# Padded SBUF slots and weight units, and four instruction orders for the three-term split matmuls, chosen per feed-forward block

A Trainium2 kernel in Tile, reviewed for correctness before it was run.

## The reference

~~~python
import math
import jax, jax.numpy as jnp
from jax import lax
import numpy as np
D_MODEL = 1024
BATCH = 1
SEQ = 512
DEPTH = 2
N_A_LAYERS = DEPTH // 2
N_B_LAYERS = DEPTH - N_A_LAYERS
D_FF = 256 * ((8 * D_MODEL // 3 + 255) // 256)
CONV_WIDTH = 3
HEAD_DIM = 64
N_HEADS = D_MODEL // (2 * HEAD_DIM)
Q_BLOCK = 128
EPS = 1e-6
LAMBDA_STD = 0.1
kernel_name = "yoco_shortconv_diffattn_macaron"
def rms_norm(x, g):
    xf = x.astype(jnp.float32)
    y = xf * lax.rsqrt(jnp.mean(xf * xf, axis=-1, keepdims=True) + EPS)
    return (y * g.astype(jnp.float32)).astype(x.dtype)
def swiglu(h, w_gate, w_up, w_down):
    return (jax.nn.silu(h @ w_gate) * (h @ w_up)) @ w_down
def short_conv_mixer(h, w_in, w_conv, w_out):
    gate_b, gate_c, u = jnp.split(h @ w_in, 3, axis=-1)
    z = lax.conv_general_dilated(
        gate_c * u, w_conv[:, None, :], window_strides=(1,),
        padding=[(CONV_WIDTH - 1, 0)], dimension_numbers=("NWC", "WIO", "NWC"),
        feature_group_count=D_MODEL)
    return (gate_b * z) @ w_out
def shared_kv(x, g_kv, w_kv):
    b, s, _ = x.shape
    k, v = jnp.split(rms_norm(x, g_kv) @ w_kv, 2, axis=-1)
    k = k.reshape(b, s, N_HEADS, 2, HEAD_DIM)
    v = v.reshape(b, s, N_HEADS, 2 * HEAD_DIM)
    return k, v
def diff_attention(h, k, v, w_q, lq1, lk1, lq2, lk2, g_subln, w_o, lambda_init):
    b, s, _ = h.shape
    q = (h @ w_q).reshape(b, s, N_HEADS, 2, HEAD_DIM) * (HEAD_DIM ** -0.5)
    f32 = jnp.float32
    lam = (jnp.exp(jnp.sum(lq1.astype(f32) * lk1.astype(f32)))
           - jnp.exp(jnp.sum(lq2.astype(f32) * lk2.astype(f32))) + lambda_init)
    n_blocks = s // Q_BLOCK
    q_blocks = jnp.moveaxis(q.reshape(b, n_blocks, Q_BLOCK, N_HEADS, 2, HEAD_DIM), 1, 0)
    key_pos = jnp.arange(s)
    def block(args):
        qb, i = args
        scores = jnp.einsum("bqhcd,bkhcd->bhcqk", qb, k).astype(f32)
        q_pos = i * Q_BLOCK + jnp.arange(Q_BLOCK)
        causal = key_pos[None, :] <= q_pos[:, None]
        p = jax.nn.softmax(jnp.where(causal, scores, -jnp.inf), axis=-1)
        a = p[:, :, 0] - lam * p[:, :, 1]
        return jnp.einsum("bhqk,bkhe->bqhe", a.astype(v.dtype), v)
    o = lax.map(block, (q_blocks, jnp.arange(n_blocks)))
    o = jnp.moveaxis(o, 0, 1).reshape(b, s, N_HEADS, 2 * HEAD_DIM)
    o = rms_norm(o, g_subln) * (1.0 - lambda_init)
    return o.reshape(b, s, D_MODEL) @ w_o
def setup_inputs(seed: int = 0) -> dict:
    key = jax.random.key(seed)
    ks = jax.random.split(key, 20)
    f32 = jnp.float32
    nrm = lambda k, shape, fan_in: jax.random.normal(k, shape, f32) * (fan_in ** -0.5)
    return {
        "x": jax.random.normal(ks[0], (BATCH, SEQ, D_MODEL), f32),
        "g_norm": 1.0 + 0.02 * jax.random.normal(ks[1], (DEPTH, 6, D_MODEL), f32),
        "w_ffn_gate": nrm(ks[2], (DEPTH, 2, D_MODEL, D_FF), D_MODEL),
        "w_ffn_up": nrm(ks[3], (DEPTH, 2, D_MODEL, D_FF), D_MODEL),
        "w_ffn_down": nrm(ks[4], (DEPTH, 2, D_FF, D_MODEL), D_FF),
        "w_conv_in": nrm(ks[5], (N_A_LAYERS, D_MODEL, 3 * D_MODEL), D_MODEL),
        "w_conv": nrm(ks[6], (N_A_LAYERS, CONV_WIDTH, D_MODEL), CONV_WIDTH),
        "w_conv_out": nrm(ks[7], (N_A_LAYERS, D_MODEL, D_MODEL), D_MODEL),
        "g_kv": 1.0 + 0.02 * jax.random.normal(ks[8], (D_MODEL,), f32),
        "w_kv": nrm(ks[9], (D_MODEL, 2 * D_MODEL), D_MODEL),
        "w_q": nrm(ks[10], (N_B_LAYERS, D_MODEL, D_MODEL), D_MODEL),
        "lambda_q1": LAMBDA_STD * jax.random.normal(ks[11], (N_B_LAYERS, HEAD_DIM), f32),
        "lambda_k1": LAMBDA_STD * jax.random.normal(ks[12], (N_B_LAYERS, HEAD_DIM), f32),
        "lambda_q2": LAMBDA_STD * jax.random.normal(ks[13], (N_B_LAYERS, HEAD_DIM), f32),
        "lambda_k2": LAMBDA_STD * jax.random.normal(ks[14], (N_B_LAYERS, HEAD_DIM), f32),
        "g_subln": 1.0 + 0.02 * jax.random.normal(ks[15], (N_B_LAYERS, 2 * HEAD_DIM), f32),
        "w_o": nrm(ks[16], (N_B_LAYERS, D_MODEL, D_MODEL), D_MODEL),
    }
def reference(x, g_norm, w_ffn_gate, w_ffn_up, w_ffn_down, w_conv_in, w_conv, w_conv_out,
              g_kv, w_kv, w_q, lambda_q1, lambda_k1, lambda_q2, lambda_k2, g_subln, w_o):
    k = v = None
    for layer in range(DEPTH):
        g = g_norm[layer]
        f = swiglu(rms_norm(x, g[0]), w_ffn_gate[layer, 0], w_ffn_up[layer, 0], w_ffn_down[layer, 0])
        x = x + 0.5 * rms_norm(f, g[1])
        h = rms_norm(x, g[2])
        if layer < N_A_LAYERS:
            m = short_conv_mixer(h, w_conv_in[layer], w_conv[layer], w_conv_out[layer])
        else:
            j = layer - N_A_LAYERS
            lambda_init = 0.8 - 0.6 * math.exp(-0.3 * layer)
            m = diff_attention(h, k, v, w_q[j], lambda_q1[j], lambda_k1[j], lambda_q2[j],
                               lambda_k2[j], g_subln[j], w_o[j], lambda_init)
        x = x + rms_norm(m, g[3])
        f = swiglu(rms_norm(x, g[4]), w_ffn_gate[layer, 1], w_ffn_up[layer, 1], w_ffn_down[layer, 1])
        x = x + 0.5 * rms_norm(f, g[5])
        if layer == N_A_LAYERS - 1:
            k, v = shared_kv(x, g_kv, w_kv)
    return x
_drawn_inputs = setup_inputs
def setup_inputs(seed=0):
    import zlib
    import numpy as np
    out = dict(_drawn_inputs(seed))
    spreads = {}
    factors = {'g_kv': 3.571, 'lambda_k2': 2.741, 'g_subln': 5.225}
    for name, (base, spread) in spreads.items():
        noise = np.random.default_rng([zlib.crc32(name.encode()), seed]).standard_normal(out[name].shape)
        drawn = base * np.exp(spread * noise) if base else spread * noise
        out[name] = __import__('jax').numpy.asarray(drawn.astype(out[name].dtype))
    for name, factor in factors.items():
        out[name] = (out[name] * factor).astype(out[name].dtype)
    return out
~~~

## The kernel before

This version passed the check below.

~~~python
import math
from contextlib import ExitStack
import concourse.bass as bass
import concourse.tile as tile
from concourse import mybir
from concourse.masks import make_identity
from concourse._compat import with_exitstack
F32 = mybir.dt.float32
F32R = mybir.dt.float32r
BF16 = mybir.dt.bfloat16
AF = mybir.ActivationFunctionType
ALU = mybir.AluOpType
AX = mybir.AxisListType
PSUM = bass.MemoryType.PSUM
P = 128
D = 1024
S = 512
FF = 2816
NK = D // P
NF = FF // P
NH = 8
HD = 64
EPS = 1e-6
CHUNKS = [(0, 7), (7, 14), (14, 22)]
LAST_CHUNKS = [(0, 8), (8, 16), (16, 22)]
HALVES = [(0, 256), (256, 512)]
FULL = (0, 512)
HEAD_PAIRS = 3
TAIL = 4
POST_FIRST = 4
WUNITS = 7
TEMPS = 4
HALF_TEMPS = 10
RAW = 2
LAMBDA_INIT = 0.8 - 0.6 * math.exp(-0.3 * 1)
MASKED = -3.0e38
@with_exitstack
def yoco_kernel(ctx: ExitStack, tc, i, out):
    nc = tc.nc
    const = ctx.enter_context(tc.tile_pool(name="const", bufs=1))
    xpool = ctx.enter_context(tc.tile_pool(name="xpool", bufs=1))
    apool = ctx.enter_context(tc.tile_pool(name="apool", bufs=5 * NK))
    mpool = ctx.enter_context(tc.tile_pool(name="mpool", bufs=1))
    wraw = ctx.enter_context(tc.tile_pool(name="wraw", bufs=RAW))
    wsp = ctx.enter_context(tc.tile_pool(name="wsp", bufs=WUNITS))
    tpool = ctx.enter_context(tc.tile_pool(name="tpool", bufs=1))
    small = ctx.enter_context(tc.tile_pool(name="small", bufs=4))
    rpool = ctx.enter_context(tc.tile_pool(name="rpool", bufs=1))
    def slot(dtype, name):
        return apool.tile([P, S], dtype, tag="a", name=name)
    def parts_of(name):
        return slot(F32R, name + "_hi"), slot(F32R, name + "_lo")
    def large(dtype, name):
        return mpool.tile([P, 4, 2 + S], dtype, tag="l", name=name, bufs=2)
    def temp(n=S, name="t"):
        if n <= S // 2:
            return tpool.tile([P, S // 2], F32, tag="th", name=name, bufs=HALF_TEMPS)[:, :n]
        return tpool.tile([P, S], F32, tag="t", name=name, bufs=TEMPS)[:, :n]
    ps = ctx.enter_context(tc.tile_pool(name="ps", bufs=6, space=PSUM))
    pst = ctx.enter_context(tc.tile_pool(name="pst", bufs=2, space=PSUM))
    nc.scalar.preload_act_table_set("abs_reciprocal_sqrt_and_small")
    halves = {}
    for n in (D, 2 * HD):
        halves[n] = const.tile([P, P], F32, name=f"half{n}")
        nc.vector.memset(halves[n], -0.5 / n)
    eps = const.tile([P, 1], F32, name="eps")
    nc.vector.memset(eps, EPS)
    gn = const.tile([P, 12, NK], F32, name="gn")
    nc.scalar.dma_start(gn, i["gn"])
    gkv = const.tile([P, NK], F32, name="gkv")
    nc.scalar.dma_start(gkv, i["gkv"])
    wcv = const.tile([P, NK, 3], F32, name="wcv")
    nc.scalar.dma_start(wcv, i["wcv"])
    gsub = const.tile([P, 1], F32, name="gsub")
    nc.scalar.dma_start(gsub, i["gsub"])
    x = xpool.tile([P, NK, S], F32, name="x")
    def load_x(k, n, t):
        nc.sync.dma_start(x[:, k : k + n, t[0] : t[1]], i["x"][:, k : k + n, t[0] : t[1]])
    half_g = const.tile([P, 12, NK], F32, name="half_g")
    nc.vector.tensor_scalar_mul(half_g, gn, 0.5)
    def pair_of_units(name):
        hi = wsp.tile([P, 1024], F32R, tag="whi", name=name + "hi")
        lo = wsp.tile([P, 1024], F32R, tag="wlo", name=name + "lo")
        return hi, lo
    def unit(src, n, pieces=1, between=lambda: None):
        raw = wraw.tile([P, 1024], F32, tag="raw", name="raw")
        hi, lo = pair_of_units("w")
        for j in range(pieces):
            if j > 0:
                between()
            z = slice(j * n // pieces, (j + 1) * n // pieces)
            nc.sync.dma_start(raw[:, z], src[:, z])
            nc.scalar.copy(hi[:, z], raw[:, z])
            nc.vector.tensor_tensor(lo[:, z], raw[:, z], hi.bitcast(F32)[:, z], op=ALU.subtract)
        return hi, lo
    def split(dst_hi, dst_lo, src, on_act=True):
        if on_act:
            nc.scalar.copy(dst_hi, src)
        else:
            nc.vector.tensor_copy(dst_hi, src)
        nc.vector.tensor_tensor(dst_lo, src, dst_hi.bitcast(F32), op=ALU.subtract)
    def products(acc, pairs, first=True, last=True):
        n = len(pairs)
        for j, (wh, wl, ah, al) in enumerate(pairs):
            nc.tensor.matmul(acc, wh, ah, start=first and j == 0, stop=False)
            nc.tensor.matmul(acc, wh, al, start=False, stop=False)
            nc.tensor.matmul(acc, wl, ah, start=False, stop=last and j == n - 1)
    def cols(u, k):
        return u[0][:, k * P : (k + 1) * P], u[1][:, k * P : (k + 1) * P]
    def sums(us, t):
        return [ps.tile([P, S], F32, tag="ps", name="acc")[:, : t[1] - t[0]] for _ in us]
    def projects(us, h, t, accs=None, ks=None, nk=None):
        accs = accs or sums(us, t)
        for k in ks or range(len(h)):
            hh, hl = h[k]
            for u, acc in zip(us, accs):
                pair = cols(u, k) + (hh[:, t[0] : t[1]], hl[:, t[0] : t[1]])
                products(acc, [pair], k == 0, k == (nk or len(h)) - 1)
        return accs
    def project(u, h, t):
        return projects([u], h, t)[0]
    def inv_rms(total, dst, n, by_log=False):
        y = temp(n, "n_y")
        if by_log:
            nc.scalar.activation(y, total, AF.Ln, bias=eps, scale=-2.0)
            nc.scalar.activation(y, y, AF.Exp, scale=-0.5)
        else:
            nc.scalar.activation(y, total, AF.Abs_reciprocal_sqrt, bias=eps, scale=-2.0)
        q = temp(n, "n_q")
        nc.scalar.square(q, y)
        nc.vector.scalar_tensor_tensor(q, total, -0.5 * EPS, q, op0=ALU.add, op1=ALU.mult)
        nc.vector.scalar_tensor_tensor(dst, q, 1.5, y, op0=ALU.add, op1=ALU.mult)
    def squares_of(accs, src, m):
        acc = accs[m % 2]
        if m < 2:
            nc.scalar.square(acc, src)
        else:
            sq = temp(src.shape[-1], "sq")
            nc.scalar.square(sq, src)
            nc.vector.tensor_tensor(acc, acc, sq, op=ALU.add)
    def total_of(accs, n, merge):
        tot = pst.tile([P, S], F32, tag="st", name="tot")[:, :n]
        if merge:
            nc.vector.tensor_tensor(accs[1], accs[0], accs[1], op=ALU.add)
            nc.tensor.matmul(tot, halves[D], accs[1], start=True, stop=True)
            return tot
        for j, acc in enumerate(accs):
            nc.tensor.matmul(tot, halves[D], acc, start=j == 0, stop=j == 1)
        return tot
    def new_h():
        return [parts_of("h") for _ in range(NK)]
    class Prenorm:
        def __init__(self, gi):
            self.gi, self.h = gi, new_h()
            self.r2 = rpool.tile([P, S], F32, tag="r2", name="r2")
        def hi(self, k, t):
            a, b = t
            nc.scalar.mul(self.h[k][0][:, a:b], x[:, k, a:b], gn[:, self.gi, k : k + 1])
        def lo(self, k, t):
            a, b = t
            hh, hl = self.h[k]
            nc.vector.scalar_tensor_tensor(
                hl[:, a:b],
                x[:, k, a:b],
                gn[:, self.gi, k : k + 1],
                hh.bitcast(F32)[:, a:b],
                op0=ALU.mult,
                op1=ALU.subtract,
            )
        def rest(self, t):
            a, b = t
            accs = [rpool.tile([P, S // 2], F32, tag=z, name=z) for z in ("xacc0", "xacc1")]
            for k in range(NK):
                squares_of(accs, x[:, k, a:b], k)
            inv_rms(total_of(accs, b - a, a > 0), self.r2[:, a:b], b - a)
    def post(f, r1, c, t, after, ks=range(NK)):
        a, b = t
        for k in ks:
            d = temp(b - a, "d")
            nc.vector.scalar_tensor_tensor(d, f[k][:, a:b], c[:, k : k + 1], r1, op0=ALU.mult, op1=ALU.mult)
            nc.vector.tensor_tensor(x[:, k, a:b], x[:, k, a:b], d, op=ALU.add)
            after.hi(k, t)
            if k > 0:
                after.lo(k - 1, t)
        if k == NK - 1:
            after.lo(k, t)
    idents = []
    def run(steps):
        for _ in steps:
            pass
    def closing(groups, c, after, then, step=2):
        f = [slot(F32, "f") if p is None else p for p in groups.parts]
        faccs = [rpool.tile([P, S], F32, tag=z, name=z) for z in ("facc0", "facc1")]
        def finish(ms, t):
            a, b = t
            for m, acc in zip(ms, groups(ms, t)):
                if groups.parts[m] is None:
                    nc.scalar.copy(f[m][:, a:b], acc)
                else:
                    nc.vector.tensor_tensor(f[m][:, a:b], f[m][:, a:b], acc, op=ALU.add)
                squares_of([z[:, a:b] for z in faccs], f[m][:, a:b], m)
        def rms(t):
            a, b = t
            for m in range(NK - TAIL, NK):
                finish([m], t)
            r1 = temp(b - a, "r1")
            inv_rms(total_of([z[:, a:b] for z in faccs], b - a, a == 0), r1, b - a)
            return r1
        for m in range(0, NK - TAIL, step):
            finish(range(m, m + step), FULL)
        one, two = HALVES
        post(f, rms(one), c, one, after)
        r1 = rms(two)
        ahead = then(one)
        next(ahead, None)
        after.rest(one)
        post(f, r1, c, two, after, range(POST_FIRST))
        next(ahead, None)
        post(f, r1, c, two, after, range(POST_FIRST, NK))
        run(ahead)
        after.rest(two)
        run(then(two))
    class Groups:
        def __init__(self, load, a, parts=None):
            self.load, self.a, self.units, self.begun = load, a, {}, {}
            self.parts = parts or [None] * NK
        def take(self, m):
            if m not in self.units:
                self.units[m] = self.load(m)
            return self.units[m]
        def __call__(self, ms, t):
            us = [self.take(m) for m in ms]
            if ms[0] in self.begun and t == FULL:
                return projects(us, self.a, t, *self.begun[ms[0]])
            return projects(us, self.a, t)
        def begin(self, m, ks):
            accs = self.begun[m][0] if m in self.begun else sums([m], FULL)
            projects([self.take(m)], self.a, FULL, accs, ks, NK)
            self.begun[m] = accs, range(ks[-1] + 1, NK)
    class ByTokens:
        def __init__(self, src):
            self.src = src
            self.f = {}
            self.x = {}
            for z in range(2):
                both = large(F32, "xt").rearrange("p a b -> p (a b)")
                for j in range(4):
                    self.x[2 * z + j // 2, j % 2] = both[:, j * S : (j + 1) * S]
        def load_g(self):
            self.g = [slot(F32, "g") for _ in range(2)]
            for z, half in enumerate(self.g):
                nc.scalar.dma_start(half, i["gtok"][:, z * S : (z + 1) * S].broadcast_to([P, S]))
                nc.vector.tensor_scalar_mul(half, half, 0.5)
        def turn(self, tt):
            for half in range(2):
                tr = pst.tile([P, S], F32, tag="st", name="xtr")
                for j in range(4):
                    nc.tensor.transpose(
                        tr[:, j * P : (j + 1) * P], x[:, 4 * half + j, tt * P : (tt + 1) * P], idents[0]
                    )
                nc.scalar.copy(self.x[tt, half], tr)
        def __call__(self, m0, m1, a, last):
            us = {}
            if last:
                self.load_g()
            order = [(tt, half) for half in range(2) for tt in range(S // P)]
            for tt, half in sorted(order) if last else order:
                if half not in us:
                    us[half] = [
                        unit(self.src[half][:, m * S : (m + 2) * S], 2 * S) for m in range(m0, m1, 2)
                    ]
                acc = ps.tile([P, S], F32, tag="ps", name="d_acc")
                for k in range(m1 - m0):
                    ah, al = (z[:, tt * P : (tt + 1) * P] for z in a[k])
                    wh, wl = (z[:, k % 2 * S : (k % 2 + 1) * S] for z in us[half][k // 2])
                    nc.tensor.matmul(acc, ah, wh, start=k == 0, stop=False)
                    nc.tensor.matmul(acc, al, wh, start=False, stop=False)
                    nc.tensor.matmul(acc, ah, wl, start=False, stop=k == m1 - m0 - 1)
                if m0 == 0:
                    self.f[tt, half] = slot(F32, "f")
                    nc.scalar.copy(self.f[tt, half], acc)
                else:
                    f = self.f[tt, half]
                    nc.vector.tensor_tensor(f, f, acc, op=ALU.add)
                if last:
                    self.finish(tt, half)
        def finish(self, tt, half):
            f = self.f[tt, half]
            if half == 0:
                self.sums = small.tile([P, 2], F32, tag="top", name="fsum")
            sq = slot(F32, "sq")
            nc.scalar.activation(sq, f, AF.Square, accum_out=self.sums[:, half : half + 1])
            nc.vector.tensor_tensor(self.scaled(tt, half), f, self.g[half], op=ALU.mult)
            if half == 0:
                return
            tot = small.tile([P, 1], F32, tag="nl", name="ftot")
            nc.vector.tensor_scalar(
                tot, self.sums[:, 0:1], self.sums[:, 1:2], -0.5 / D, op0=ALU.add, op1=ALU.mult
            )
            r = small.tile([P, 1], F32, tag="nl", name="fr")
            inv_rms(tot, r, 1)
            for z in range(2):
                y = self.scaled(tt, z)
                nc.vector.scalar_tensor_tensor(y, y, r, self.x[tt, z], op0=ALU.mult, op1=ALU.add)
                nc.sync.dma_start(out[tt][:, z * S : (z + 1) * S], y)
        def scaled(self, tt, half):
            if (tt, half, "s") not in self.f:
                self.f[tt, half, "s"] = slot(F32, "fg")
            return self.f[tt, half, "s"]
    def ffn(l, s, h, pn, extra=None):
        r2 = pn.r2
        parts = [None] * NK
        load = lambda m, *cut: (unit(i["wg"][l, s, m], 1024, *cut), unit(i["wu"][l, s, m], 1024))
        us, act = [], []
        def gate(accs, t, a):
            p, q = t
            n = q - p
            g, up = accs
            gs = temp(n, "gs")
            nc.vector.tensor_tensor(gs, g, r2[:, p:q], op=ALU.mult)
            us = temp(n, "us")
            nc.vector.tensor_tensor(us, up, r2[:, p:q], op=ALU.mult)
            nc.scalar.activation(gs, gs, AF.Silu)
            nc.vector.tensor_tensor(us, us, gs, op=ALU.mult)
            split(a[0][:, p:q], a[1][:, p:q], us)
        def start(*cut):
            us.extend(load(m, *(cut if m == 0 else ())) for m in range(HEAD_PAIRS))
            act.extend(parts_of("act") for _ in range(HEAD_PAIRS))
        def head(t, first=False):
            if not us:
                start()
            if first:
                accs = [project(u, h, t) for m in range(2) for u in us[m]]
            else:
                accs = projects([*us[0], *us[1]], h, t)
            yield
            gate(accs[:2], t, act[0])
            gate(accs[2:], t, act[1])
            yield
            for m in range(2, HEAD_PAIRS):
                gate(projects(us[m], h, t), t, act[m])
        def body(after=None, then=None):
            chunks = CHUNKS if then else LAST_CHUNKS
            if not then:
                by_tokens = ByTokens(i["wdt"])
            for ci, (m0, m1) in enumerate(chunks):
                a = act if ci == 0 else []
                for m in range(m0 + len(a), m1):
                    a.append(parts_of("act"))
                    gate(projects(load(m), h, FULL), FULL, a[-1])
                if not then:
                    by_tokens(m0, m1, a, ci == len(chunks) - 1)
                    if ci == 0:
                        for tt in range(S // P):
                            by_tokens.turn(tt)
                    continue
                n = m1 - m0
                down = Groups(lambda m: unit(i["wd"][2 * l + s, m][:, m0 * P : m1 * P], n * P), a, parts)
                if ci == 0 and extra is not None:
                    extra()
                if ci == len(CHUNKS) - 1:
                    closing(down, half_g[:, 6 * l + (1 if s == 0 else 5), :], after, then)
                    continue
                for m in range(NK):
                    (acc,) = down([m], FULL)
                    if parts[m] is None:
                        parts[m] = slot(F32, "f")
                        nc.scalar.copy(parts[m], acc)
                    else:
                        nc.vector.tensor_tensor(parts[m], parts[m], acc, op=ALU.add)
        head.start = start
        return head, body
    def conv(l, h, pn):
        r2 = pn.r2
        rr = rpool.tile([P, S], F32, tag="rr", name="rr")
        y, us, cus = [], [], []
        load = lambda m: [unit(i["wci"][j * NK + m], 1024) for j in (1, 2, 0)]
        def tile_of(m, t, accs):
            p, q = t
            n = q - p
            c, u, b = accs
            cs = temp(n, "cs")
            nc.scalar.copy(cs, c)
            if m == 0:
                nc.scalar.square(rr[:, p:q], r2[:, p:q])
            if p == 0:
                if m % 4 == 0:
                    z = large(F32, "cu")
                    nc.vector.memset(z[:, :, 0:2], 0.0)
                    cus.extend(z[:, k, :] for k in range(4))
                y.append(parts_of("y"))
            cu = cus[m]
            v = cu[:, 2 + p : 2 + q]
            nc.vector.tensor_tensor(v, u, cs, op=ALU.mult)
            nc.vector.tensor_tensor(v, v, rr[:, p:q], op=ALU.mult)
            z = temp(n, "z")
            nc.scalar.mul(z, v, wcv[:, m, 2:3])
            nc.vector.scalar_tensor_tensor(z, cu[:, 1 + p : 1 + q], wcv[:, m, 1:2], z, op0=ALU.mult, op1=ALU.add)
            nc.vector.scalar_tensor_tensor(z, cu[:, p:q], wcv[:, m, 0:1], z, op0=ALU.mult, op1=ALU.add)
            nc.vector.tensor_tensor(z, z, b, op=ALU.mult)
            nc.vector.tensor_tensor(z, z, r2[:, p:q], op=ALU.mult)
            split(y[m][0][:, p:q], y[m][1][:, p:q], z)
        def head(t):
            if t[0] == 0:
                us.extend(load(m) for m in range(2))
            accs = projects(us[0], h, t)
            yield
            tile_of(0, t, accs)
            yield
            tile_of(1, t, projects(us[1], h, t))
        def body(after, then):
            for m in range(2, NK):
                tile_of(m, FULL, projects(load(m), h, FULL))
            closing(Groups(lambda m: unit(i["wco"][m], 1024), y), gn[:, 6 * l + 3, :], after, then)
        return head, body
    def attention(l, h, pn, xkv):
        c = const
        ident = c.tile([P, P], F32, name="ident")
        make_identity(nc, ident)
        idents.append(ident)
        ident16 = c.tile([P, P], BF16, name="ident16")
        nc.vector.tensor_copy(ident16, ident)
        mask = c.tile([P, P], BF16, name="mask")
        nc.gpsimd.memset(mask, 0.0)
        nc.gpsimd.affine_select(
            out=mask, in_=mask, compare_op=ALU.is_ge, fill=MASKED, base=0, pattern=[[-1, P]], channel_multiplier=1
        )
        gs = c.tile([P, 1], F32, name="gs")
        nc.vector.tensor_scalar_mul(gs, gsub, 1.0 - LAMBDA_INIT)
        lam = temp(4 * HD, "lam")
        nc.scalar.dma_start(lam, i["lam"].broadcast_to([P, 4 * HD]))
        lprod = temp(2 * HD, "lprod")
        nc.vector.tensor_tensor(lprod, lam[:, : 2 * HD], lam[:, 2 * HD :], op=ALU.mult)
        lsum = c.tile([P, 2], F32, name="lsum")
        nc.vector.reduce_sum(lsum, lprod.rearrange("p (n d) -> p n d", d=HD), axis=AX.X)
        lexp = c.tile([P, 2], F32, name="lexp")
        nlam = c.tile([P, 1], F32, name="nlam")
        NB = S // P
        r2 = pn.r2
        us, qs = [], []
        def query(n, t, acc):
            a, b = t
            nc.vector.tensor_tensor(qs[n][:, a:b], acc, r2[:, a:b], op=ALU.mult)
        def head(t):
            if t[0] == 0:
                us.extend(unit(i["wq"][n], 1024) for n in range(6))
                qs.extend(slot(F32, "q") for _ in range(NH))
            accs = projects(us[:4], h, t)
            yield
            for n, acc in enumerate(accs):
                query(n, t, acc)
            for n in range(4, 6):
                query(n, t, projects([us[n]], h, t)[0])
        def body(after, then):
            table = tc.keep_in_program_order(nc.scalar.preload_act_table_set("natural_log_exp_and_others"))
            with tc.issue_after(table.ins):
                nc.scalar.activation(lexp, lsum, AF.Exp)
            nc.vector.tensor_tensor(nlam, lexp[:, 1:2], lexp[:, 0:1], op=ALU.subtract)
            nc.vector.tensor_scalar_add(nlam, nlam, -LAMBDA_INIT)
            hkv = new_h()
            for n in range(len(us), NH):
                query(n, FULL, project(unit(i["wq"][n], 1024), h, FULL))
                if n < NH - 1:
                    for k in range(3 * (n - 6), min(3 * (n - 6 + 1), NK) if n < NH - 2 else NK):
                        split(hkv[k][0], hkv[k][1], xkv[k])
            v = {}
            vu = {}
            def values(half, tts):
                accs = {tt: ps.tile([P, S], F32, tag="ps", name="v_acc") for tt in tts}
                for kk in range(NK // 2):
                    if (half, kk) not in vu:
                        vu[half, kk] = unit(i["wv"][half][:, kk * 1024 : (kk + 1) * 1024], 1024)
                    uh, ul = vu[half, kk]
                    for j in range(2):
                        k = 2 * kk + j
                        for tt in tts:
                            ah, al = (z[:, tt * P : (tt + 1) * P] for z in hkv[k])
                            wh, wl = (z[:, j * S : (j + 1) * S] for z in (uh, ul))
                            nc.tensor.matmul(accs[tt], ah, wh, start=k == 0, stop=False)
                            nc.tensor.matmul(accs[tt], al, wh, start=False, stop=False)
                            nc.tensor.matmul(accs[tt], ah, wl, start=False, stop=k == NK - 1)
                for tt in tts:
                    v[half, tt] = parts_of("v")
                    split(*v[half, tt], accs[tt])
            kacc, ku, kq, aT, mixed, pv = {}, {}, {}, {}, {}, {}
            def keys(n, k0, k1):
                if k0 == 0:
                    kacc[n] = ps.tile([P, S], F32, tag="ps", name="k_acc")
                    ku[n] = unit(i["wk"][n], 1024)
                for k in range(k0, k1):
                    products(kacc[n], [cols(ku[n], k) + tuple(hkv[k])], k == 0, k == NK - 1)
                if k1 == NK:
                    split(kq[n][2], kq[n][3], kacc[n])
            def queries(n):
                hi, lo = pair_of_units("kq")
                kq[n] = [hi[:, :S], lo[:, :S], hi[:, S:], lo[:, S:]]
                split(kq[n][0], kq[n][1], qs[n])
            def scores(n, qt):
                qh, ql, kh, kl = kq[n]
                w = (qt + 1) * P
                qq = slice(qt * P, w)
                top, neg, sums, inv = (
                    small.tile([P, 2], F32, tag=z, name=z) for z in ("top", "neg", "sums", "inv")
                )
                sc = [ps.tile([P, S], F32, tag="ps", name="sc")[:, :w] for _ in range(2)]
                for j, (q, k) in enumerate(((qh, kh), (qh, kl), (ql, kh))):
                    for cc, s in enumerate(sc):
                        r = slice(cc * HD, (cc + 1) * HD)
                        nc.tensor.matmul(s, q[r, qq], k[r, :w], start=j == 0, stop=False)
                for cc, s in enumerate(sc):
                    nc.tensor.matmul(s[:, qt * P :], ident16, mask, start=False, stop=True)
                    nc.vector.tensor_reduce(top[:, cc : cc + 1], s, axis=AX.X, op=ALU.max)
                nc.vector.tensor_scalar_mul(neg, top, -(HD**-0.5))
                e = [temp(w, "e") for _ in sc]
                for cc, s in enumerate(sc):
                    z = slice(cc, cc + 1)
                    nc.scalar.activation(e[cc], s, AF.Exp, bias=neg[:, z], scale=HD**-0.5, accum_out=sums[:, z])
                nc.vector.reciprocal(inv, sums)
                nl = small.tile([P, 1], F32, tag="nl", name="nl")
                nc.vector.tensor_scalar_mul(nl, inv[:, 1:2], nlam)
                nc.scalar.mul(e[1], e[1], nl)
                nc.vector.scalar_tensor_tensor(e[0], e[0], inv[:, 0:1], e[1], op0=ALU.mult, op1=ALU.add)
                mixed[n, qt] = e[0]
            def block(z, j, qt):
                return z[:, (3 * j + qt) * P : (3 * j + NB) * P]
            def turn(n, qt):
                if qt == NB - 1:
                    aT[n] = [large(F32R, z).rearrange("p a b -> p (a b)")[:, : 13 * P] for z in ("aT_hi", "aT_lo")]
                tr = pst.tile([P, NB, P], F32, tag="st", name="tr")
                for j in range(qt + 1):
                    nc.tensor.transpose(tr[:, j, :], mixed[n, qt][:, j * P : (j + 1) * P], ident)
                dst = [z.rearrange("p (j s) -> p j s", s=P)[:, qt : 4 * qt + 1 : 3, :] for z in aT[n]]
                split(*dst, tr[:, : qt + 1, :])
            def attend(n):
                oacc = ps.tile([P, S], F32, tag="ps", name="oacc")
                e0 = (n % 4) * P
                for j in range(NB):
                    vh, vl = (z[:, e0 : e0 + P] for z in v[n // 4, j])
                    ah, al = (block(z, j, j) for z in aT[n])
                    q = slice(j * P, S)
                    nc.tensor.matmul(oacc[:, q], vh, ah, start=j == 0, stop=False)
                    nc.tensor.matmul(oacc[:, q], vh, al, start=False, stop=False)
                    nc.tensor.matmul(oacc[:, q], vl, ah, start=False, stop=j == NB - 1)
                nc.scalar.copy(qs[n], oacc)
                pv[n] = temp(S, "osq")
                nc.scalar.square(pv[n], qs[n])
            def sub_norm(n):
                tot = pst.tile([P, S], F32, tag="st", name="otot")
                nc.tensor.matmul(tot, halves[2 * HD], pv[n], start=True, stop=True)
                ro = temp(S, "ro")
                inv_rms(tot, ro, S, by_log=True)
                nc.vector.scalar_tensor_tensor(qs[n], qs[n], gs, ro, op0=ALU.mult, op1=ALU.mult)
            on = []
            wo = Groups(lambda m: unit(i["wo"][m], 1024), on)
            def normed(*ns):
                for n in ns:
                    on.append(parts_of("on"))
                    split(*on[n], qs[n])
            values(0, range(NB))
            queries(0)
            keys(0, 0, NK)
            values(1, range(NB))
            scores(0, 3)
            for n in range(NH):
                more = n < NH - 1
                if more:
                    queries(n + 1)
                    keys(n + 1, 0, 4)
                scores(n, 2)
                if not more:
                    normed(4, 5)
                    wo.begin(0, range(0, 4))
                turn(n, 3)
                if n > 0:
                    attend(n - 1)
                if more:
                    keys(n + 1, 4, NK)
                else:
                    wo.begin(0, range(4, 6))
                scores(n, 1)
                scores(n, 0)
                if n > 0:
                    sub_norm(n - 1)
                if n == 5:
                    normed(0, 1, 2, 3)
                if not more:
                    wo.begin(1, range(0, 6))
                    wo.begin(2, range(0, 4))
                turn(n, 2)
                if more:
                    scores(n + 1, 3)
                turn(n, 1)
                turn(n, 0)
            normed(6)
            attend(NH - 1)
            sub_norm(NH - 1)
            normed(7)
            closing(wo, gn[:, 6 * l + 3, :], after, then, step=1)
        return head, body
    xkv = []
    def keep():
        for _ in range(2):
            z = large(F32, "xkv")
            xkv.extend(z[:, k, :S] for k in range(4))
        for k in range(NK):
            nc.vector.scalar_tensor_tensor(xkv[k], x[:, k, :], gkv[:, k : k + 1], pn.r2, op0=ALU.mult, op1=ALU.mult)
    subs = [
        lambda p: ffn(0, 0, p.h, p),
        lambda p: conv(0, p.h, p),
        lambda p: ffn(0, 1, p.h, p),
        lambda p: ffn(1, 0, p.h, p, keep),
        lambda p: attention(1, p.h, p, xkv),
        lambda p: ffn(1, 1, p.h, p),
    ]
    pn = Prenorm(0)
    head, body = subs[0](pn)
    one, two = HALVES
    def first(k, n, t):
        load_x(k, n, t)
        for j in range(k, k + n):
            pn.hi(j, t)
            pn.lo(j, t)
    first(0, 2, one)
    head.start(2, lambda: (first(2, 2, one), first(4, 2, one), first(6, 2, one)))
    ahead = head(one, True)
    next(ahead)
    pn.rest(one)
    first(0, 4, two)
    first(4, 4, two)
    run(ahead)
    pn.rest(two)
    run(head(two))
    for j in range(1, len(subs)):
        nxt = Prenorm(2 * j)
        head, next_body = subs[j](nxt)
        body(nxt, head)
        body, pn = next_body, nxt
    body()
def _tiles(w):
    k, m = w.shape
    return w.reshape(k // P, P, m // P, P).transpose(2, 1, 0, 3).reshape(m // P, P, k)
def _cols(v):
    import numpy as np
    return np.moveaxis(v.reshape(*v.shape[:-1], NK, P), -1, 0)
def kernel(**inputs):
    import numpy as np
    import concourse.bacc as bacc
    from concourse.bass_utils import run_bass_kernel_spmd
    a = {k: np.asarray(v) for k, v in inputs.items()}
    stack = lambda w: np.stack([np.stack([_tiles(z) for z in y]) for y in w])
    w_kv = a["w_kv"]
    arrays = {
        "x": a["x"].reshape(S, NK, P).transpose(2, 1, 0),
        "gn": _cols(a["g_norm"].reshape(12, D)),
        "gkv": _cols(a["g_kv"]),
        "wg": stack(a["w_ffn_gate"]),
        "wu": stack(a["w_ffn_up"]),
        "wd": stack(a["w_ffn_down"].reshape(1, 4, FF, D)[:, :3])[0],
        "wci": _tiles(a["w_conv_in"][0]),
        "wcv": np.moveaxis(_cols(a["w_conv"][0]), 1, 2),
        "wco": _tiles(a["w_conv_out"][0]),
        "wk": _tiles(w_kv[:, :D]),
        "wv": w_kv[:, D:].reshape(NK, P, 2, S).transpose(2, 1, 0, 3).reshape(2, P, NK * S),
        "wq": _tiles(a["w_q"][0]),
        "wo": _tiles(a["w_o"][0]),
        "wdt": a["w_ffn_down"][1, 1].reshape(NF, P, 2, S).transpose(2, 1, 0, 3).reshape(2, P, NF * S),
        "gtok": a["g_norm"].reshape(12, D)[11:],
        "lam": np.stack([a[n][0] for n in ("lambda_q1", "lambda_q2", "lambda_k1", "lambda_k2")]).reshape(1, 4 * HD),
        "gsub": a["g_subln"].reshape(P, 1),
    }
    arrays = {f"in_{k}": np.ascontiguousarray(v) for k, v in arrays.items()}
    nc = bacc.Bacc("TRN2", target_bir_lowering=False, num_devices=1)
    aps = {
        k[3:]: nc.dram_tensor(k, v.shape, mybir.dt.from_np(v.dtype), kind="ExternalInput").ap()
        for k, v in arrays.items()
    }
    out = nc.dram_tensor("out_x", (S // P, P, D), F32, kind="ExternalOutput").ap()
    with tile.TileContext(nc) as tc:
        yoco_kernel(tc, aps, out)
    r = run_bass_kernel_spmd(nc, [arrays], core_ids=[0])
    y = np.asarray(r.results[0]["out_x"])
    return y.reshape(1, S, D)
~~~

## The change

The activation slots and the split weight units each get four extra columns, so that consecutive buffers no longer start at multiples of a power of two. The half-width temporaries drop from ten to eight to pay for this. The three products of each hi/lo matmul can now be issued in four forms: the old order, one that keeps the moving operand, one that takes turns between the accumulators, and one that cuts each 512-column product into two halves. Each feed-forward body selects one form, so the orders run side by side in one kernel while computing the same sums.

~~~diff
--- before.py
+++ after.py
@@ -29,9 +29,10 @@
 TAIL = 4
 POST_FIRST = 4
 WUNITS = 7
 TEMPS = 4
-HALF_TEMPS = 10
+HALF_TEMPS = 8
+PAD = 4
 RAW = 2
 LAMBDA_INIT = 0.8 - 0.6 * math.exp(-0.3 * 1)
 MASKED = -3.0e38
 @with_exitstack
@@ -46,9 +47,9 @@
     tpool = ctx.enter_context(tc.tile_pool(name="tpool", bufs=1))
     small = ctx.enter_context(tc.tile_pool(name="small", bufs=4))
     rpool = ctx.enter_context(tc.tile_pool(name="rpool", bufs=1))
     def slot(dtype, name):
-        return apool.tile([P, S], dtype, tag="a", name=name)
+        return apool.tile([P, S + PAD], dtype, tag="a", name=name)[:, :S]
     def parts_of(name):
         return slot(F32R, name + "_hi"), slot(F32R, name + "_lo")
     def large(dtype, name):
         return mpool.tile([P, 4, 2 + S], dtype, tag="l", name=name, bufs=2)
@@ -78,10 +79,10 @@
         nc.sync.dma_start(x[:, k : k + n, t[0] : t[1]], i["x"][:, k : k + n, t[0] : t[1]])
     half_g = const.tile([P, 12, NK], F32, name="half_g")
     nc.vector.tensor_scalar_mul(half_g, gn, 0.5)
     def pair_of_units(name):
-        hi = wsp.tile([P, 1024], F32R, tag="whi", name=name + "hi")
-        lo = wsp.tile([P, 1024], F32R, tag="wlo", name=name + "lo")
+        hi = wsp.tile([P, 1024 + PAD], F32R, tag="whi", name=name + "hi")[:, :1024]
+        lo = wsp.tile([P, 1024 + PAD], F32R, tag="wlo", name=name + "lo")[:, :1024]
         return hi, lo
     def unit(src, n, pieces=1, between=lambda: None):
         raw = wraw.tile([P, 1024], F32, tag="raw", name="raw")
         hi, lo = pair_of_units("w")
@@ -98,22 +99,37 @@
             nc.scalar.copy(dst_hi, src)
         else:
             nc.vector.tensor_copy(dst_hi, src)
         nc.vector.tensor_tensor(dst_lo, src, dst_hi.bitcast(F32), op=ALU.subtract)
+    form = ["stationary"]
     def products(acc, pairs, first=True, last=True):
         n = len(pairs)
         for j, (wh, wl, ah, al) in enumerate(pairs):
-            nc.tensor.matmul(acc, wh, ah, start=first and j == 0, stop=False)
-            nc.tensor.matmul(acc, wh, al, start=False, stop=False)
-            nc.tensor.matmul(acc, wl, ah, start=False, stop=last and j == n - 1)
+            terms = [(wh, ah), (wh, al), (wl, ah)]
+            if form[0] == "moving":
+                terms = [(wh, ah), (wl, ah), (wh, al)]
+            w = ah.shape[-1]
+            cuts = [(0, w // 2), (w // 2, w)] if form[0] == "halves" and w == S else [(0, w)]
+            for z, (p, q) in enumerate(terms):
+                for c0, c1 in cuts:
+                    begins = first and j == 0 and z == 0 and c0 == 0
+                    nc.tensor.matmul(acc[:, c0:c1], p, q[:, c0:c1], start=begins, stop=last and j == n - 1 and z == 2, skip_group_check=True)
     def cols(u, k):
         return u[0][:, k * P : (k + 1) * P], u[1][:, k * P : (k + 1) * P]
     def sums(us, t):
         return [ps.tile([P, S], F32, tag="ps", name="acc")[:, : t[1] - t[0]] for _ in us]
     def projects(us, h, t, accs=None, ks=None, nk=None):
         accs = accs or sums(us, t)
         for k in ks or range(len(h)):
             hh, hl = h[k]
+            if form[0] == "turns":
+                for z in range(3):
+                    for u, acc in zip(us, accs):
+                        wh, wl = cols(u, k)
+                        p, q = ((wh, hh), (wh, hl), (wl, hh))[z]
+                        begins, ends = k == 0 and z == 0, k == (nk or len(h)) - 1 and z == 2
+                        nc.tensor.matmul(acc, p, q[:, t[0] : t[1]], start=begins, stop=ends)
+                continue
             for u, acc in zip(us, accs):
                 pair = cols(u, k) + (hh[:, t[0] : t[1]], hl[:, t[0] : t[1]])
                 products(acc, [pair], k == 0, k == (nk or len(h)) - 1)
         return accs
@@ -340,8 +356,9 @@
             for m in range(2, HEAD_PAIRS):
                 gate(projects(us[m], h, t), t, act[m])
         def body(after=None, then=None):
             chunks = CHUNKS if then else LAST_CHUNKS
+            form[0] = {(0, 0): "stationary", (0, 1): "moving", (1, 0): "turns", (1, 1): "halves"}[l, s]
             if not then:
                 by_tokens = ByTokens(i["wdt"])
             for ci, (m0, m1) in enumerate(chunks):
                 a = act if ci == 0 else []
~~~

## The check

The check is the build for the chip, then a run in the instruction-level simulator with its race detector on. The run must end, and the outputs must be finite and agree with the reference within bounds. The ways it can end:

A. it passes
B. a data race: two accesses to the same memory (SBUF, PSUM or DRAM) that nothing orders, a PSUM bank conflict among them
C. a semaphore race: a wait that different increments can meet, or an increment or clear that is not ordered with a wait and can change what the wait sees
D. deadlock or hang: instructions wait on each other for ever, whether the build finds the cycle, the simulator stops, or the run times out
E. NaN or inf turns up in an output or on the way
F. wrong values: finite, but they differ from the reference by more than the check allows
G. a read of memory that was never written or still holds another tile's data, or an access out of bounds
H. the build refuses the kernel: no space, an operand or instruction that the hardware rules do not allow, or a check of the builder such as low-precision accumulation
I. the chip stops the program with an error

## The review, before the run

**SBUF space.** This is tight, so it was counted per partition with 32-byte padding.
- Before: const 3136, x 16384, slots 40 × 2048 = 81920, large 2 × 8224 = 16448, raw 8192, units 14 × 4096 = 57344.
- Also before: temporaries 10 × 1024 + 4 × 2048 = 18432, small 640, rpool 10240. The total is 212736, against the roughly 208 KiB that the Trainium skill's SBUF page leaves usable on trn2.
- After: slots are 2064 bytes, padded to 2080, adding 1280. Units are 4112, padded to 4128, adding 448. Two fewer half temporaries save 2048. The total is 212416, so it fits. Nine half temporaries would not have fitted.

**Fewer half-width temporaries.** Slots of a tag are given in code order, so eight suffice if no point in code order has more than eight live.
- In `closing`, `r1` lives across `after.rest(one)` (`sq`, or `n_y` and `n_q`), the head's `gs`/`us` or `cs`/`z`, and `d`. That is about four at most.
- In attention, `mixed[n, 1]` and `mixed[n, 0]` plus one second-branch `e` make three. `lam` and `lprod` are consumed at once.
- The last block's `inv_rms(tot, r, 1)` needs two.
- The earliest unscheduled instruction can therefore always get its slot, and no cycle forms.

**Slices instead of tiles.** `slot` and `pair_of_units` now return a column slice.
- `temp` already did this, and `dst_hi.bitcast(F32)` was already applied to slices such as `a[0][:, p:q]`.
- `hi[:, S:]` in `queries` is taken on the 1024-wide slice, so it still has 512 columns. No reader touches the pad, so its unwritten bytes never matter.

**"stationary" and "moving".** All three terms are present. The start is on `z == 0` and the stop on `z == 2`. Only the order of summation changes.

**"turns".** It is set in `ffn(1, 0)` and stays in force through attention.
- Each accumulator is its own bank, so interleaved starts clear nothing of one another.
- `wo.begin` passes `nk=NK`, so a partial range does not stop early. The resumed call uses `len(h)`, which is 8 once `normed(7)` has run. `begins` and `ends` each hold once per accumulator.
- First writes of the accumulators keep their old order, so the six `ps` buffers see the same allocation sequence.
- `keys` goes through `products`, which treats this form as the old order.

**"halves": least trusted.** It applies in the last feed-forward body where `w == S`. `begins` requires `c0 == 0`, so columns 256–511 are never started explicitly.
- The Trainium skill's PSUM page says a starting matmul clears the written bits of the whole 2 KiB bank on its quadrants. A later matmul without the flag overwrites where the bit is clear.
- `acc` is 512 fp32 columns, exactly one bank, and all 128 partitions are written. The left half's start therefore clears the right half's bits, and the right half's first product overwrites stale data. The other matmuls accumulate. A start on both halves would instead have cleared the left half's bits and lost its first term.
- Order matters: the right half must not precede the start. Both are PE writes to one bank of one tile, which dependency tracking serialises, and PE runs matmuls in order.
- Both halves carry the stop, and `gate` reads the full width only after both.
- `skip_group_check=True` spares the group check. The remaining doubt is whether some check treats the unstarted half as a read of old bytes.

**Races and semaphores.** No manual semaphore exists here, and slot reuse is ordered by releases that depend on all accessors. The raw DMA path is unchanged, and `ByTokens` keeps its own matmul loop.

**Numerics.** The same three products are summed in fp32, with at most a reordering. No low-times-low term appears or disappears.

Chances: A 86%, B 1%, C 1%, D 2%, E 1%, F 3%, G 2%, H 4%, I 0%.
Forecast: A

## The result

The version passed the check. It also gave the right result on a Trainium2 chip.

## Which parts matter

Each of these was run through the same check:

- the change without its part at lines 105 to 107 (from `nc.tensor.matmul(acc, wh, ah, start=first and j == 0, stop=False)`) of the kernel before: passed the check
- the change without its part at lines 116 to 344 (from `for u, acc in zip(us, accs):`) of the kernel before: passed the check

## Why

The version passed the check and gave the right result on a Trainium2 chip. The two shorter versions passed as well. The reasons below come from reading the code. The runs show that the rest of the change passes without either of the two parts that were left out; the padding and the smaller temporary count were not left out in any run.

**The cut products.** In the `"halves"` form each accumulator opens with one starting matmul, because `begins = first and j == 0 and z == 0 and c0 == 0`. That matmul writes columns 0–255. Columns 256–511 are first written without a start.
- This is sound because `acc` is `[P, S]` fp32, exactly one 2 KiB bank over all 128 partitions. The Trainium skill's PSUM page says a starting matmul clears the written bits of the whole bank on the quadrants it writes. The right half's first product then overwrites, and the later ones add.
- The form applies only where `w == S`. That is the gate and up products of the last feed-forward body, tiles 3 to 21, so 38 accumulators.
- Dropping `and c0 == 0` would let the right half's start clear the left half's bits. The left half's next product would then overwrite its first term, giving finite wrong values (not run).
- Issuing the right half first, with the start still on the left half, would lose the right half's first term in the same way (not run). Both halves are TensorE writes to one bank of one tile, and they stay in code order.

**Starts and stops in the other forms.** `"moving"` swaps the second and third terms. The stop follows the position `z == 2`, so it still falls on the last matmul. Had it stayed tied to `wl, ah`, the stop would have come one matmul early (not run).

In `"turns"` the accumulators are separate banks, so a start in one clears nothing in another. The end is `k == (nk or len(h)) - 1 and z == 2`. In `begin`, `nk` is `NK`, so a partial range does not stop. The resumed call sees eight entries of `on`, because `normed(7)` comes before `closing(wo, ...)`. The first writes of the accumulators also keep their order, so the six `ps` buffers are handed out as before.

**Space.** By count, each partition needs 212416 bytes, against 212736 before and about 212992 usable. The pads cost 1280 bytes in the slots and 448 in the units, and dropping two half temporaries returns 2048. Leaving `HALF_TEMPS` at 10 would give 214464 by the same count, which does not fit (not run).

**Fewer temporaries.** No point in code order was found with more than about four half-width temporaries live, so eight slots are enough. Fewer slots than are live at once would make a later first write wait on a slot whose reader comes after it (not run).

**Padded buffers.** `[:, :S]` and `[:, :1024]` hide the pad from every user. Without the second slice, `hi[:, S:]` in `queries` would be 516 columns wide against a 512-column `kacc` (not run).

**What the runs with a part left out decide.**
- Without the new matmul loop in `products`, the pads, the eight temporaries and `"turns"` still passed.
- Without the part that holds the `"turns"` block and the line that selects a form, `form[0]` stays `"stationary"`. The new loop then ran only in the old order, and passed.
- `"moving"` and `"halves"` therefore ran only in the full version.

**Not settled.** The size of the numerical margin, whether `skip_group_check=True` is needed, and whether any form or the padding is faster.

## On a chip

Here the chip was tried and gave the right result. A simulator pass alone would have left open whether the hardware clears written bits over the whole bank, which the `"halves"` form relies on; the Trainium skill's PSUM page reports that rule as measured on trn2. Nothing shown covers repeated chip runs or timing.

## The review in hindsight

The forecast was right. The deciding step was to work the `"halves"` form through the written bits: one start, one bank exactly filled, the right half overwriting first and adding afterwards. That explains why the missing start on columns 256–511 is correct. The byte count closed the space question with a few hundred bytes to spare.

One real gap, without effect here, is where each form is in force. The review says `"turns"` "stays in force through attention". Each head after the first runs inside the previous body's `closing`, by `ahead = then(one)` and `run(then(two))`. The head of the last feed-forward block therefore also runs under `"turns"`, and the head of `ffn(1, 0)` runs under `"moving"`. Following `form[0]` through those calls would have shown it. Both heads work on 256 columns with each accumulator in its own bank, so the starts and stops still hold.

The remaining doubt it named, a check that might treat the unstarted half as a read of old bytes, did not come true.

## What to carry to other kernels

When one accumulation is cut into column ranges of the same PSUM bank, check that the first matmul issued there carries the start and that no other start is issued there while a range still has products to add, because a start clears the written bits of the whole bank on its quadrants. When matmuls are reordered, check that start and stop follow the position in the sequence and not a particular operand. When buffers are padded in an almost full SBUF, add up every pool with its padding, and check that users still see the old width through a slice.
